# A change to a kernel

A Trainium2 kernel in Tile for eight cores. Each change is traced through the code before it is run; then its result is given, and at the end why.

## The inputs

From the reference program:

~~~python
D_MODEL = 2048
BATCH = 1
SEQ = 256
DEPTH = 1
DEC_BATCH = 1
DEC_SEQ = 512
PAST_LEN = 128
H_A = 8
DK_A = 128
DV_A = 128
W_A = H_A * DV_A
CONV_DIM = 2 * H_A * DK_A + H_A * DV_A
KCONV = 5
CHUNK = 64
H_B = 8
Q_LORA = 1536
KV_LORA = 512
D_NOPE = 128
D_ROPE = 64
DV_B = 128
W_B = H_B * DV_B
Q_BLOCK = 128
ROPE_THETA = 10000.0
EPS = 1e-6
IN_SPLITS = (CONV_DIM, W_A, H_A, H_A, H_A, H_A, Q_LORA, KV_LORA, D_ROPE, W_B, D_MODEL, D_MODEL)
N_IN = sum(IN_SPLITS)
kernel_name = 'hybrid_gdn_mla_gated_encoder'
_drawn_inputs = setup_float32
def setup_float32(seed: int = 0) -> dict:
    key = jax.random.key(0)
    ks = jax.random.split(key, 24)
    nrm = lambda k, shape, fan: jax.random.normal(k, shape, jnp.float32) * (fan ** -0.5)
    gain = lambda k, shape: 1.0 + 0.02 * jax.random.normal(k, shape, jnp.float32)
    def dt_bias(k):
        dt = jnp.exp(jax.random.uniform(k, (DEPTH, H_A), jnp.float32) * (math.log(0.1) - math.log(0.001)) + math.log(0.001))
        return dt + jnp.log(-jnp.expm1(-dt))
    def a_log(k):
        return jnp.log(jax.random.uniform(k, (DEPTH, H_A), jnp.float32, 1.0, 16.0))
    return {
        'x_prompt': jax.random.normal(ks[0], (BATCH, SEQ, D_MODEL), jnp.float32),
        'x_sample': jax.random.normal(ks[1], (DEC_BATCH, DEC_SEQ, D_MODEL), jnp.float32),
        'norm_in': gain(ks[2], (DEPTH, D_MODEL)),
        'w_in': nrm(ks[3], (DEPTH, D_MODEL, N_IN), D_MODEL),
        'conv_w': nrm(ks[4], (DEPTH, KCONV, CONV_DIM), KCONV),
        'a_log_f': a_log(ks[5]),
        'dt_bias_f': dt_bias(ks[6]),
        'a_log_b': a_log(ks[7]),
        'dt_bias_b': dt_bias(ks[8]),
        'o_norm_a': gain(ks[9], (DEPTH, DV_A)),
        'q_a_norm': gain(ks[10], (DEPTH, Q_LORA)),
        'w_q_b': nrm(ks[11], (DEPTH, Q_LORA, H_B * (D_NOPE + D_ROPE)), Q_LORA),
        'kv_a_norm': gain(ks[12], (DEPTH, KV_LORA)),
        'w_kv_b': nrm(ks[13], (DEPTH, KV_LORA, H_B * (D_NOPE + DV_B)), KV_LORA),
        'w_pa': nrm(ks[14], (DEPTH, W_A, D_MODEL), W_A),
        'w_pb': nrm(ks[15], (DEPTH, W_B, D_MODEL), W_B),
        'w_out': nrm(ks[16], (DEPTH, D_MODEL, D_MODEL), D_MODEL),
        'norm_f': gain(ks[17], (D_MODEL,)),
    }
def setup_float32(seed=0):
    import zlib
    import numpy as np
    out = dict(_drawn_inputs(seed))
    spreads = {}
    factors = {'norm_in': 5.514, 'o_norm_a': 28.193, 'q_a_norm': 8.0, 'kv_a_norm': 8.0, 'norm_f': 7.974}
    for name, (base, spread) in spreads.items():
        noise = np.random.default_rng([zlib.crc32(name.encode()), seed]).standard_normal(out[name].shape)
        drawn = base * np.exp(spread * noise) if base else spread * noise
        out[name] = __import__('jax').numpy.asarray(drawn.astype(out[name].dtype))
    for name, factor in factors.items():
        out[name] = (out[name] * factor).astype(out[name].dtype)
    return out
def setup_inputs():
    return {k: jnp.asarray(v).astype(jnp.bfloat16) for k, v in setup_float32(0).items()}
~~~

## The kernel

This version passes the check below. Parts that the changes do not touch are left out, as marked.

~~~python
from contextlib import ExitStack
import ml_dtypes
import numpy as np
from concourse import bass, mybir
from concourse.libnrt import PhysicalAddress, get_dma_mask_from_physical, logical_to_physical_core_id
BF = mybir.dt.bfloat16
F32 = mybir.dt.float32
AF = mybir.ActivationFunctionType
ALU = mybir.AluOpType
AX = mybir.AxisListType.X
ET = mybir.EngineType
GROUP = [list(range(8))]
EPS = 1e-6
NT = 6
ALL = ("core_a", "core_b", "hbm")
SEGS = ((0, 256), (256, 512))
def input_shard_spec():
    return {
        "w_q_b": (None, None, ALL),
        "w_kv_b": (None, None, ALL),
        "w_pa": (None, None, ALL),
        "w_pb": (None, None, ALL),
# ... lines 23 to 29 left out
def _consts():
    i = np.arange(128)
    tri = np.stack([(i[:, None] <= i[None, :]), (i[:, None] >= i[None, :])]).astype(np.float32)
    lv = []
    for b in (1, 2, 4, 8, 16, 32, 64):
        j, c = i[:, None], i[None, :]
        same = (j // (2 * b)) == (c // (2 * b))
        f = same & ((j // b) % 2 == 0) & ((c // b) % 2 == 1)
        lv.append(np.stack([f, f.T]))
    lv = np.stack(lv).astype(np.float32)
    pos = np.concatenate([np.arange(256), np.arange(512)]).astype(np.float32)
    inv = (10000.0 ** (-np.arange(0, 64, 2, dtype=np.float32) / 64)).astype(np.float32)
    ang = pos[:, None] * inv[None, :]
    cs = np.stack([np.cos(ang), np.sin(ang)]).astype(np.float32)
    cs = cs.reshape(2, 6, 128, 32).transpose(2, 0, 1, 3).copy()
    return tri, lv, cs
def kernel(tc, ins, outs):
    nc = tc.nc
    with ExitStack() as es:
        pid = nc.partition_id()
        R = es.enter_context(tc.sbuf_pool(name="R", bufs=1))
        C = es.enter_context(tc.sbuf_pool(name="c", bufs=1))
        W = es.enter_context(tc.sbuf_pool(name="wk", bufs=1))
        RO = es.enter_context(tc.sbuf_pool(name="rot", bufs=2))
        PS = es.enter_context(tc.psum_pool(name="ps", bufs=3))
        es.enter_context(tc.manual_schedule(engines={ET.PE, ET.Activation, ET.DVE, ET.SP}))
        _body(tc, nc, ins, outs, pid, R, C, W, RO, PS)
def _body(tc, nc, ins, outs, pid, R, C, W, RO, PS):
    bf = ml_dtypes.bfloat16
    tri_np, lv_np, cs_np = _consts()
    cb = np.concatenate([np.eye(128, dtype=np.float32), lv_np.transpose(2, 0, 1, 3).reshape(128, 14 * 128),
                         tri_np.transpose(1, 0, 2).reshape(128, 256),
                         (tri_np.transpose(1, 0, 2).reshape(128, 256) - 1) * 30000], axis=1)
    cb_d = nc.inline_tensor(cb.astype(bf))
    cf_d = nc.inline_tensor(np.concatenate([tri_np.transpose(1, 0, 2).reshape(128, 256), cs_np.reshape(128, 384)], axis=1).copy())
    w_in = ins["w_in"][0]
    V, S, G, T, SY = nc.vector, nc.scalar, nc.gpsimd, nc.tensor, nc.sync
    K = 1024
    def psum(tag, shape, dt=F32, bufs=3):
        return PS.tile(shape, dt, tag=tag, name=tag, bufs=bufs)
    zer = C.tile([128, 512], BF, name="zer")
    G.memset(zer[:], 0.0)
    xs = []
    for t in range(NT):
        off = 44 * K + t * 4 * K if t < 3 else 80 * K + 512 + (t - 3) * 4 * K
        xt = R.tile([128, 2048], BF, offset=off, name=f"x{t}")
        src = ins["x_prompt"][0, t * 128:(t + 1) * 128, :] if t < 2 else ins["x_sample"][0, (t - 2) * 128:(t - 1) * 128, :]
        SY.dma_start(out=xt[:], in_=src)
        xs.append(xt)
        if t == 2:
            ginb = C.tile([128, 16], BF, name="ginb")
            SY.dma_start(out=ginb[:], in_=ins["norm_in"].rearrange("o (k p) -> p (o k)", p=128))
        if t == 0:
            cbt = C.tile([128, 128 + 1792 + 512], BF, name="cbt")
            SY.dma_start(out=cbt[:, 0:128], in_=cb_d[:, 0:128])
    ident = cbt[:, 0:128]
    lv = cbt[:, 128:1920].rearrange("p (l d c) -> p l d c", l=7, d=2)
    trib = cbt[:, 1920:2176].rearrange("p (d c) -> p d c", d=2)
    mneg = cbt[:, 2176:2432].rearrange("p (d c) -> p d c", d=2)
    gin = C.tile([128, 16], F32, name="gin")
    def load_w(slot, off, cols=128):
        wt = R.tile([128, 16, cols], BF, offset=(24 + 4 * slot) * K, name=f"w{off}")
        SY.dma_start(out=wt[:], in_=w_in[:, bass.ds(pid * cols + off, cols)].rearrange("(k p) c -> p k c", p=128))
        return wt
    O_A, O_Q, O_R, O_GA, O_GB, O_MA, O_MB = 4096, 4128, 6176, 3072, 6240, 7264, 9312
    cw = C.tile([128, 3, 5], BF, name="cw")
    cwf = C.tile([128, 3, 5], F32, name="cwf")
    for s in range(3):
        SY.dma_start(out=cw[:, s, :], in_=ins["conv_w"][0][:, bass.ds(pid * 128 + s * 1024, 128)].rearrange("k c -> c k"))
    wk = load_w(0, 1024)
    wq_a = load_w(1, 0)
    w32 = C.tile([128, 16, 32], BF, name="w32")
    SY.dma_start(out=w32[:], in_=w_in[:, O_A:O_A + 32].rearrange("(k p) c -> p k c", p=128))
    wabr = C.tile([128, 16, 68], BF, name="wabr")
    SY.dma_start(out=wabr[:, :, 4:68], in_=w_in[:, O_R:O_R + 64].rearrange("(k p) c -> p k c", p=128))
    wv = load_w(2, 2048)
    wlat = load_w(3, O_Q, 256)
    SY.dma_start(out=cbt[:, 128:], in_=cb_d[:, 128:])
    cft = C.tile([128, 640], F32, name="cft")
    SY.dma_start(out=cft[:], in_=cf_d[:, :])
    tri = cft[:, 0:256].rearrange("p (d c) -> p d c", d=2)
    cs = cft[:, 256:640].rearrange("p (a t c) -> p a t c", a=2, t=NT)
    hp = C.tile([128, 4], F32, name="hp")
    hpb = C.tile([128, 4], BF, name="hpb")
    for n, k in enumerate(("a_log_f", "a_log_b", "dt_bias_f", "dt_bias_b")):
        SY.dma_start(out=hpb[:, n:n + 1], in_=ins[k].broadcast_to((128, 1)))
    onab = C.tile([128, 1], BF, name="onab")
    SY.dma_start(out=onab[:], in_=ins["o_norm_a"].rearrange("o p -> p o"))
    lgain = C.tile([128, 16], BF, name="lgain")
    SY.dma_start(out=lgain[:, 0:12], in_=ins["q_a_norm"].rearrange("o (k p) -> p (o k)", p=128))
    SY.dma_start(out=lgain[:, 12:16], in_=ins["kv_a_norm"].rearrange("o (k p) -> p (o k)", p=128))
    ones = C.tile([128, 128], BF, name="ones")
    G.memset(ones[:], 1.0)
    onesf = C.tile([128, 128], F32, name="onesf")
    G.memset(onesf[:], 1.0)
    pidg = nc.gpsimd.partition_id()
    raws = []
    for s in range(3):
        rw = [R.tile([128, n + 4], BF, offset=108 * K + s * 1600 + sg * 544, name=f"raw{s}{sg}") for sg, (_, n) in enumerate(SEGS)]
        for sg, (_, n) in enumerate(SEGS):
            G.memset(rw[sg][:, 0:2], 0.0)
            G.memset(rw[sg][:, n + 2:n + 4], 0.0)
        raws.append(rw)
    xnT = [R.tile([128, 16, 256], BF, offset=0, name="xnTP"), R.tile([128, 16, 512], BF, offset=8 * K, name="xnTS")]
    ss = C.tile([128, NT], F32, name="ss")
    rs = C.tile([128, NT], F32, name="rs")
    mhalf = C.tile([128, 16], F32, name="mhalf")
    G.memset(mhalf[:], -0.5)
    def rsqrt(out, in_, bias):
        if bias:
            G.tensor_scalar(out=out, in0=in_, scalar1=bias, scalar2=1.0, op0=ALU.add, op1=ALU.mult)
            in_ = out
        n = int(np.prod(out.shape[1:]))
        mh = mhalf[:, 0:n]
        if len(out.shape) == 3:
            mh = mh.rearrange("p (a b) -> p a b", a=out.shape[1])
        G.tensor_tensor(out=out, in0=in_, in1=mh, op=ALU.pow)
    R2048 = float(np.sqrt(2048.0))
    def stats(t, eng):
        junk = R.tile([128, 2048], BF, offset=(60 + 4 * (t % 3)) * K, name=f"junk{t}")
        if eng == "S":
            S.activation(out=junk[:], in_=xs[t][:], func=AF.Square, scale=1.0 / R2048, accum_out=ss[:, t:t + 1])
        else:
            V.tensor_tensor_reduce(out=junk[:], in0=xs[t][:], in1=xs[t][:], scale=1.0 / 2048, scalar=0.0,
                                   op0=ALU.mult, op1=ALU.add, accum_out=ss[:, t:t + 1])
    def scale(t, eng):
        if eng == "V":
            V.tensor_scalar(out=xs[t][:], in0=xs[t][:], scalar1=rs[:, t:t + 1], scalar2=None, op0=ALU.mult)
        else:
            G.tensor_scalar(out=xs[t][:], in0=xs[t][:], scalar1=rs[:, t:t + 1], scalar2=1.0, op0=ALU.mult, op1=ALU.mult)
    def transp(t0):
        sg = 0 if t0 == 0 else 1
        c0 = 0 if t0 < 4 else 256
        for k2 in range(8):
            pt = psum("gd", [128, 2, 256], BF)
            for kk in range(2):
                for q in range(2):
                    T.transpose(pt[:, kk, q * 128:(q + 1) * 128], xs[t0 + q][:, (2 * k2 + kk) * 128:(2 * k2 + kk + 1) * 128], ident)
            if k2 in (0, 2, 4, 6, 7):
                V.tensor_tensor(out=xnT[sg][:, 2 * k2:2 * k2 + 2, c0:c0 + 256], in0=pt[:],
                                in1=gin[:, 2 * k2:2 * k2 + 2].unsqueeze(2).broadcast_to((128, 2, 256)), op=ALU.mult)
            else:
                for kk in range(2):
                    k = 2 * k2 + kk
                    S.activation(out=xnT[sg][:, k, c0:c0 + 256], in_=pt[:, kk, :], func=AF.Copy, scale=gin[:, k:k + 1])
    def project(wt, evac, c0=0, segs=(0, 1)):
        for sg in segs:
            n = SEGS[sg][1]
            pp = psum("acc", [128, n])
            for k in range(16):
                T.matmul(pp[:], lhsT=wt[:, k, c0:c0 + 128], rhs=xnT[sg][:, k, :], start=(k == 0), stop=(k == 15))
                if k % 4 == 3:
                    if k == 15:
                        evac(pp, sg)
                    yield 4 * n / 1950.0
    def run(gen):
        for _ in gen:
            pass
    warm = C.tile([128, 1], F32, name="warm")
    S.activation(out=warm[:], in_=zer[:, 0:1], func=AF.Exp)
    stats(0, "S")
    stats(1, "V")
    rsqrt(rs[:, 0:2], ss[:, 0:2], EPS)
    stats(2, "S")
    scale(0, "V")
    scale(1, "V")
    stats(3, "V")
    rsqrt(rs[:, 2:4], ss[:, 2:4], EPS)
    V.tensor_copy(out=gin[:], in_=ginb[:])
    stats(4, "S")
    transp(0)
    scale(3, "G")
    scale(2, "V")
    stats(5, "S")
    rsqrt(rs[:, 4:6], ss[:, 4:6], EPS)
    transp(2)
    scale(5, "G")
    scale(4, "V")
    chan = [W.tile([128, 768], BF, name=f"ch{s}") for s in range(3)]
    caccs = {}
    def ev_conv(s):
        def ev(pp, sg):
            t0, n = SEGS[sg]
            raw = raws[s][sg]
            S.activation(out=raw[:, 2:n + 2], in_=pp[:], func=AF.Copy)
            if sg == 0:
                caccs[s] = R.tile([128, 768], F32, offset=(105 if s == 0 else 102) * K, name=f"cacc{s}")
            acc = caccs[s]
            V.tensor_scalar(out=acc[:, t0:t0 + n], in0=raw[:, 0:n], scalar1=cwf[:, s, 0:1], scalar2=None, op0=ALU.mult)
            for k in range(1, 5):
                V.scalar_tensor_tensor(out=acc[:, t0:t0 + n], in0=raw[:, k:k + n], scalar=cwf[:, s, k:k + 1],
                                       in1=acc[:, t0:t0 + n], op0=ALU.mult, op1=ALU.add)
        return ev
    def silu(s):
        acc = caccs[s]
        th = RO.tile([128, 768], BF, name="th", bufs=1)
        S.activation(out=th[:], in_=acc[:], func=AF.Tanh, scale=0.5)
        V.scalar_tensor_tensor(out=chan[s][:], in0=th[:], scalar=1.0, in1=acc[:], op0=ALU.add, op1=ALU.mult)
    V.tensor_copy(out=cwf[:], in_=cw[:])
    run(project(wk, ev_conv(1), segs=(0,)))
    transp(4)
    run(project(wk, ev_conv(1), segs=(1,)))
    run(project(wq_a, ev_conv(0)))
    silu(1)
    G.tensor_copy(out=wabr[:, :, 0:4].rearrange("p k (f o) -> p k f o", o=1),
                  in_=w32[:].rearrange("p k (f h) -> p k f h", f=4)[:, :, :, bass.ds(pidg, 1)])
    abr = W.tile([128, NT, 68], F32, name="abr")
    for t in range(NT):
        pp = psum("acc", [128, 68])
        xt = xnT[0][:, :, t * 128:(t + 1) * 128] if t < 2 else xnT[1][:, :, (t - 2) * 128:(t - 1) * 128]
        for k in range(16):
            T.matmul(pp[:], lhsT=xt[:, k, :], rhs=wabr[:, k, :], start=(k == 0), stop=(k == 15))
        S.activation(out=abr[:, t, :], in_=pp[:], func=AF.Copy)
    wga = load_w(0, O_GA)
    run(project(wv, ev_conv(2)))
    silu(0)
    wgb = load_w(1, O_GB)
    wq = R.tile([128, 12, 192], BF, offset=80 * K + 512, name="wq")
    SY.dma_start(out=wq[:], in_=ins["w_q_b"][0].rearrange("(k p) c -> p k c", p=128))
    wkv = R.tile([128, 4, 256], BF, offset=85 * K, name="wkv")
    SY.dma_start(out=wkv[:], in_=ins["w_kv_b"][0].rearrange("(k p) c -> p k c", p=128))
    G.tensor_tensor(out=wq[:], in0=wq[:], in1=lgain[:, 0:12].unsqueeze(2).broadcast_to((128, 12, 192)), op=ALU.mult)
    G.tensor_tensor(out=wkv[:], in0=wkv[:], in1=lgain[:, 12:16].unsqueeze(2).broadcast_to((128, 4, 256)), op=ALU.mult)
    V.tensor_copy(out=hp[:], in_=hpb[:])
    ona = C.tile([128, 1], F32, name="ona")
    V.tensor_scalar(out=ona[:], in0=onab[:], scalar1=0.5, scalar2=None, op0=ALU.mult)
    LW = 2 * 768 + 24
    lat_t = {}
    sg_t = [W.tile([128, 768], BF, name=f"sg{i}") for i in range(2)]
    gm = [W.tile([128, 768], BF, name=f"gm{m}") for m in range(4)]
    tail = {}
    def allgather(dst, src, pat="R p f -> S p R f"):
        with tc.collective(replica_groups=GROUP, shared_outs=[dst], sems=1) as cc:
            (recv,) = cc.sems
            inc = cc.remote_dma_broadcast_einops(dst, src, remote_sem=recv, repeat=pat)
            cc.wait_inc(recv, inc, acquire=[dst])
    def f_lat():
        lsendf = R.tile([128, LW // 2], F32, offset=96 * K, name="lsend")
        lsend = lsendf[:].bitcast(BF)
        sqs = [RO.tile([128, 768], BF, name="sq") for m in range(2)]
        for m in range(2):
            def ev(pp, sg, m=m):
                t0, n = SEGS[sg]
                V.tensor_copy(out=lsend[:, m * 768 + t0:m * 768 + t0 + n], in_=pp[:])
                S.activation(out=sqs[m][:, t0:t0 + n], in_=pp[:], func=AF.Square)
            yield from project(wlat, ev, c0=m * 128)
        yield 0.5
        st = psum("acc", [128, NT, 2])
        for t in range(NT):
            for m in range(2):
                T.matmul(st[:, t, m:m + 1], lhsT=sqs[m][:, t * 128:(t + 1) * 128], rhs=ones[:, 0:1], start=True, stop=True)
        V.tensor_copy(out=lsendf[:, 768:LW // 2], in_=st[:].rearrange("p t m -> p (t m)"))
        latgf = R.tile([128, 8, LW // 2], F32, offset=56 * K, name="latg")
# ... lines 283 to 285 left out
    def f_gates():
        for i, wt in enumerate((wga, wgb)):
            def ev(pp, sg, i=i):
                t0, n = SEGS[sg]
                th = RO.tile([128, 512], BF, name="thg")
                S.activation(out=th[:, 0:n], in_=pp[:], func=AF.Tanh, scale=0.5)
                V.scalar_tensor_tensor(out=sg_t[i][:, t0:t0 + n], in0=th[:, 0:n], scalar=1.0, in1=pp[:], op0=ALU.add, op1=ALU.mult)
            yield from project(wt, ev)
            if i == 0:
                V.tensor_scalar(out=sg_t[0][:], in0=sg_t[0][:], scalar1=ona[:], scalar2=None, op0=ALU.mult)
    def f_gm():
        wgm = [load_w(2, O_MB, 256)]
        for m in range(4):
            if m == 1:
                wgm.append(load_w(0, O_MA, 256))
            def ev(pp, sg, m=m):
                t0, n = SEGS[sg]
                S.activation(out=gm[m][:, t0:t0 + n], in_=pp[:], func=AF.Tanh, scale=0.5)
                V.tensor_scalar(out=gm[m][:, t0:t0 + n], in0=gm[m][:, t0:t0 + n], scalar1=0.5, scalar2=0.5, op0=ALU.mult, op1=ALU.add)
            yield from project(wgm[m // 2], ev, c0=(m % 2) * 128)
    def f_att():
        latgf = lat_t["f"]
        latg = latgf[:].rearrange("p r f -> p (r f)").bitcast(BF).rearrange("p (r f) -> p r f", r=8)
        lst = latgf[:, :, 768:LW // 2]
        lss = W.tile([128, 2, NT], F32, name="lss")
        l2 = W.tile([128, 2, 12], F32, name="l2")
        V.tensor_reduce(out=l2[:, 0, :], in_=lst[:, 0:6, :].rearrange("p r f -> p f r"), axis=AX, op=ALU.add)
        V.tensor_reduce(out=l2[:, 1, :], in_=lst[:, 6:8, :].rearrange("p r f -> p f r"), axis=AX, op=ALU.add)
        V.tensor_reduce(out=lss[:].rearrange("p a t -> p (a t)"), in_=l2[:].rearrange("p a (t m) -> p (a t) m", m=2), axis=AX, op=ALU.add)
        lrs = W.tile([128, 2, NT], F32, name="lrs")
        V.tensor_scalar(out=lss[:, 0, :], in0=lss[:, 0, :], scalar1=1.0 / 1536, scalar2=None, op0=ALU.mult)
        V.tensor_scalar(out=lss[:, 1, :], in0=lss[:, 1, :], scalar1=1.0 / 512, scalar2=None, op0=ALU.mult)
        rsqrt(lrs[:], lss[:], EPS)
        def lat(j, t):
            return latg[:, j // 2, (j % 2) * 768 + t * 128:(j % 2) * 768 + (t + 1) * 128]
        qt = R.tile([128, NT, 256], BF, offset=87 * K, name="qt")
        kt = R.tile([128, NT, 256], BF, offset=90 * K, name="kt")
        vt = R.tile([128, NT, 128], BF, offset=93 * K, name="vt")
        G.memset(qt[:, :, 192:256], 0.0)
        G.memset(kt[:, :, 192:256], 0.0)
        qpe = R.tile([128, NT, 64], F32, offset=96768, name="qpe")
# ... lines 327 to 341 left out
        for src, dst in ((abr[:, :, 4:68], kt), (qpe, qt)):
            t1, t2 = src[:, :, 0:32], src[:, :, 32:64]
            a = RO.tile([128, NT, 32], F32, name="ra", bufs=1)
            b = RO.tile([128, NT, 32], F32, name="rb", bufs=1)
# ... lines 346 to 348 left out
            a2 = RO.tile([128, NT, 32], F32, name="ra", bufs=1)
            b2 = RO.tile([128, NT, 32], F32, name="rb", bufs=1)
# ... lines 351 to 354 left out
        for n, (nm, src, c0) in enumerate((("k", kt, 0), ("q", qt, 0), ("kp", kt, 128), ("qp", qt, 128))):
# ... lines 356 to 358 left out
            dst = R.tile([128, 768], BF, offset=96 * K + 1536 * n, name=f"T{nm}")
# ... lines 360 to 365 left out
        ob = W.tile([128, 768], BF, name="ob")
        sc = float(192 ** -0.5)
        st = {}
        def scores(t):
            k0, nk = (0, 2) if t < 2 else (2, 4)
            ksl = slice(k0 * 128, (k0 + nk) * 128)
            qsl = slice(t * 128, (t + 1) * 128)
            pp = psum("acc", [128, nk * 128])
            T.matmul(pp[:], lhsT=tr["q"][:, qsl], rhs=tr["k"][:, ksl], start=True, stop=False)
            T.matmul(pp[:], lhsT=tr["qp"][:, qsl], rhs=tr["kp"][:, ksl], start=False, stop=True)
            mx = RO.tile([128, 1], F32, name="mx")
            V.reduce_max(out=mx[:], in_=pp[:], axis=AX)
            V.tensor_scalar(out=mx[:], in0=mx[:], scalar1=-sc, scalar2=None, op0=ALU.mult)
            pb = RO.tile([128, 512], BF, name="pb")
            sm = RO.tile([128, 1], F32, name="sm")
            S.activation(out=pb[:, 0:nk * 128], in_=pp[:], func=AF.Exp, scale=sc, bias=mx[:], accum_out=sm[:])
            V.reciprocal(out=sm[:], in_=sm[:])
            V.tensor_scalar(out=pb[:, 0:nk * 128], in0=pb[:, 0:nk * 128], scalar1=sm[:], scalar2=None, op0=ALU.mult)
            st[t] = (k0, nk, pb)
        def ptrans(t):
            k0, nk, pb = st[t]
            pt = psum("acc", [128, nk * 128], BF)
            for k in range(nk):
                T.transpose(pt[:, k * 128:(k + 1) * 128], pb[:, k * 128:(k + 1) * 128], ident)
            pT = RO.tile([128, 512], BF, name="pT")
            S.activation(out=pT[:, 0:nk * 128], in_=pt[:], func=AF.Copy)
            st[t] = (k0, nk, pT)
        def pv(t):
            k0, nk, pT = st[t]
            qsl = slice(t * 128, (t + 1) * 128)
            po = psum("acc", [128, 128])
            for k in range(nk):
                T.matmul(po[:], lhsT=vt[:, k0 + k, :], rhs=pT[:, k * 128:(k + 1) * 128], start=(k == 0), stop=(k == nk - 1))
            V.scalar_tensor_tensor(out=ob[:, qsl], in0=po[:], scalar=0.5, in1=sg_t[1][:, qsl], op0=ALU.mult, op1=ALU.mult)
# ... lines 400 to 409 left out
        obg = R.tile([128, 8, 768], BF, offset=80 * K + 512, name="obg")
# ... lines 411 to 431 left out
    def chain():
        yield from f_lat()
        yield from f_gates()
        yield from f_mix()
    filler = chain()
    fstate = [0.0]
    def fill(us):
        fstate[0] += us
        while fstate[0] > 0:
            c = next(filler, None)
            if c is None:
                fstate[0] = 0.0
                return
            fstate[0] -= c
    beta = W.tile([128, 2, NT], F32, name="beta")
    S.activation(out=beta[:], in_=abr[:, :, 2:4].rearrange("p t d -> p d t"), func=AF.Tanh, scale=0.5)
    V.tensor_scalar(out=beta[:], in0=beta[:], scalar1=0.5, scalar2=0.5, op0=ALU.mult, op1=ALU.add)
    xg = W.tile([128, 2, NT], F32, name="xg")
    sp = W.tile([128, 2, NT], F32, name="sp")
    for d in range(2):
        V.tensor_scalar(out=xg[:, d, :], in0=abr[:, :, d], scalar1=hp[:, 2 + d:3 + d], scalar2=None, op0=ALU.add)
    nal = W.tile([128, 2], F32, name="nal")
    S.activation(out=nal[:], in_=hp[:, 0:2], func=AF.Exp)
    S.activation(out=sp[:], in_=xg[:], func=AF.Abs)
    S.activation(out=sp[:], in_=sp[:], func=AF.Exp, scale=-1.0)
    S.activation(out=sp[:], in_=sp[:], func=AF.Ln, bias=1.0)
    V.scalar_tensor_tensor(out=xg[:], in0=xg[:], scalar=0.0, in1=sp[:], op0=ALU.max, op1=ALU.add)
    g = W.tile([128, 2, NT], F32, name="g")
    for d in range(2):
        V.tensor_scalar(out=g[:, d, :], in0=xg[:, d, :], scalar1=nal[:, d:d + 1], scalar2=-1.0, op0=ALU.mult, op1=ALU.mult)
    ghb = W.tile([128, 2, NT], BF, name="ghb")
    glo = W.tile([128, 2, NT], F32, name="glo")
    V.tensor_copy(out=ghb[:], in_=g[:])
    V.tensor_tensor(out=glo[:], in0=g[:], in1=ghb[:], op=ALU.subtract)
    ktok = W.tile([128, NT, 128], BF, name="ktok")
    qtok = W.tile([128, NT, 128], BF, name="qtok")
    vtok = W.tile([128, NT, 128], BF, name="vtok")
    kT = W.tile([128, 768], BF, name="kT")
    qT = W.tile([128, 768], BF, name="qT")
    def l2_a(s):
        sq = RO.tile([128, 768], BF, name="sq")
        V.tensor_tensor(out=sq[:], in0=chan[s][:], in1=chan[s][:], op=ALU.mult)
        return sq
    def l2_b(s, sq):
        pp = psum("gd", [128, NT])
        for t in range(NT):
            T.matmul(pp[:, t:t + 1], lhsT=sq[:, t * 128:(t + 1) * 128], rhs=ones[:, 0:1], start=True, stop=True)
        nss = W.tile([128, NT], F32, name=f"nss{s}")
        nrs = W.tile([128, NT], F32, name=f"nrs{s}")
        m = 128.0 if s == 0 else 1.0
        V.tensor_scalar(out=nss[:], in0=pp[:], scalar1=m, scalar2=4 * EPS * m, op0=ALU.mult, op1=ALU.add)
        rsqrt(nrs[:], nss[:], 0.0)
        pt = psum("gd", [128, NT, 128], BF)
        for t in range(NT):
            T.transpose(pt[:, t, :], chan[s][:, t * 128:(t + 1) * 128], ident)
        return pt, nrs
    def l2_c(s, pt, nrs):
        V.tensor_tensor(out=(qtok, ktok)[s][:], in0=pt[:], in1=nrs[:].unsqueeze(2).broadcast_to((128, NT, 128)), op=ALU.mult)
    def l2_d(s):
        src, dst = (qtok, ktok)[s], (qT, kT)[s]
        pt = psum("gd", [128, 768], BF)
        for t in range(NT):
            T.transpose(pt[:, t * 128:(t + 1) * 128], src[:, t, :], ident)
        S.activation(out=dst[:], in_=pt[:], func=AF.Copy)
    fill(6.0)
    silu(2)
# ... lines 498 to 506 left out
    l2_d(1)
    pc = psum("gd", [128, 24])
    for d in range(2):
        T.matmul(pc[:, d * 6:d * 6 + 6], lhsT=tri[:, d, :], rhs=g[:, d, :], start=True, stop=True)
    T.matmul(pc[:, 12:24], lhsT=onesf[:], rhs=g[:].rearrange("p d t -> p (d t)"), start=True, stop=True)
    gc = W.tile([128, 24], F32, name="gc")
    V.tensor_copy(out=gc[:], in_=pc[:])
    egc = W.tile([128, 24], F32, name="egc")
    S.activation(out=egc[:], in_=gc[:], func=AF.Exp)
    kd = W.tile([128, 12], F32, name="kd")
    V.tensor_tensor(out=kd[:], in0=gc[:, 12:24], in1=gc[:, 0:12], op=ALU.subtract)
    S.activation(out=kd[:], in_=kd[:], func=AF.Exp)
    fill(1.5)
    l2_d(0)
    pt = psum("gd", [128, 768], BF)
    for t in range(NT):
        T.transpose(pt[:, t * 128:(t + 1) * 128], chan[2][:, t * 128:(t + 1) * 128], ident)
    S.activation(out=vtok[:].rearrange("p t c -> p (t c)"), in_=pt[:], func=AF.Copy, scale=0.5)
    fill(1.0)
    E, qe, AT, aT, ke, kdec = {}, {}, {}, {}, {}, {}
    for d in range(2):
        E[d] = R.tile([128, 6, 128], BF, offset=44 * K + 1536 * d, name=f"E{d}")
        AT[d] = R.tile([128, 6, 128], BF, offset=47 * K + 1536 * d, name=f"AT{d}")
        aT[d] = R.tile([128, 6, 128], BF, offset=50 * K + 1536 * d, name=f"aT{d}")
        ke[d] = R.tile([128, 6, 128], BF, offset=53 * K + 1536 * d, name=f"ke{d}")
        qe[d] = R.tile([128, 6, 128], BF, offset=123 * K + 1536 * d, name=f"qe{d}")
        kdec[d] = R.tile([128, 6, 128], BF, offset=126 * K + 1536 * d, name=f"kdec{d}")
        dif = RO.tile([128, 6, 128], F32, name="dif", bufs=1)
        er = RO.tile([128, 6, 128], BF, name="er", bufs=1)
        for h in range(2):
            th_ = RO.tile([128, 3, 128], BF, name="trh")
            tl_ = RO.tile([128, 3, 128], BF, name="trl")
# ... lines 539 to 551 left out
        S.activation(out=E[d][:], in_=dif[:], func=AF.Exp)
        G.tensor_tensor(out=qe[d][:].rearrange("p t c -> p (t c)"), in0=er[:].rearrange("p t c -> p (t c)"), in1=qT[:], op=ALU.mult)
    for t0, n in ((0, 2), (2, 4)):
# ... lines 555 to 566 left out
    def masked(l, d, eng):
        bt = RO.tile([128, 6, 128], BF, name=f"bt{d}")
        eng.tensor_tensor(out=bt[:], in0=AT[d][:], in1=lv[:, l, d, :].unsqueeze(1).broadcast_to((128, 6, 128)), op=ALU.mult)
        return bt
    def half(ap, b, par):
        return ap.rearrange("p t (n two b) -> p t n two b", two=2, b=b)[:, :, :, par, :]
    U, Tm = {}, {}
    for d in range(2):
        bt = masked(0, d, V)
        U[d] = R.tile([128, 6, 128], BF, offset=114 * K + 1536 * d, name=f"U{d}")
        V.tensor_tensor(out=U[d][:], in0=ident.unsqueeze(1).broadcast_to((128, 6, 128)), in1=bt[:], op=ALU.subtract)
        pt = psum("gd", [128, 6, 128], BF)
        for u in range(6):
            T.transpose(pt[:, u, :], U[d][:, u, :], ident)
        Tm[d] = R.tile([128, 6, 128], BF, offset=117 * K + 1536 * d, name=f"Tm{d}")
        S.activation(out=Tm[d][:], in_=pt[:], func=AF.Copy)
        fill(0.6)
    bts = {(1, d): masked(1, d, (V, G)[d]) for d in range(2)}
    for l in range(1, 7):
        b = 2 ** l
        X = {}
        for d in range(2):
# ... lines 589 to 591 left out
            X[d] = RO.tile([128, 6, 128], BF, name=f"X{d}")
# ... lines 593 to 619 left out
    for d in range(2):
        nwT[d] = R.tile([128, 6, 128], BF, offset=120 * K + 1536 * d, name=f"nwT{d}")
# ... lines 622 to 627 left out
    oa = W.tile([128, 768], BF, name="oa")
    oP = [psum("ot", [128, 2, 128], bufs=2), psum("ot", [128, 4, 128], bufs=2)]
    for sg, (_, n) in enumerate(SEGS):
# ... lines 631 to 633 left out
    oss = W.tile([128, NT], F32, name="oss")
    ors = W.tile([128, NT], F32, name="ors")
    R128 = float(np.sqrt(128.0))
    def o_norm1(sg):
        t0, n = SEGS[sg]
        for t in range(t0 // 128, (t0 + n) // 128):
            junk = RO.tile([128, 128], BF, name="junko")
            S.activation(out=junk[:], in_=oP[sg][:, t - t0 // 128, :], func=AF.Square, scale=1.0 / R128, accum_out=oss[:, t:t + 1])
        c = slice(t0 // 128, (t0 + n) // 128)
        rsqrt(ors[:, c], oss[:, c], EPS)
        on = R.tile([128, n], BF, offset=102 * K + 1536 * sg, name=f"on{sg}")
        V.tensor_tensor(out=on[:].rearrange("p (t c) -> p t c", c=128), in0=oP[sg][:],
                        in1=ors[:, c].unsqueeze(2).broadcast_to((128, n // 128, 128)), op=ALU.mult)
        return on
    def o_norm2(sg, on):
        t0, n = SEGS[sg]
        pp = psum("gd", [128, n], BF)
        for u in range(n // 128):
            T.transpose(pp[:, u * 128:(u + 1) * 128], on[:, u * 128:(u + 1) * 128], ident)
        V.tensor_tensor(out=oa[:, t0:t0 + n], in0=pp[:], in1=sg_t[0][:, t0:t0 + n], op=ALU.mult)
    for step in range(4):
        act = [(ci,) + c for ci, c in enumerate(chains) if step < len(c[2])]
        vns = {}
        for ci, sg, d, tiles in act:
# ... lines 658 to 663 left out
            vn = RO.tile([128, 128], BF, name=f"vn{ci}")
# ... lines 665 to 667 left out
        for ci, sg, d, tiles in act:
# ... lines 669 to 671 left out
            if step + 1 < len(tiles):
                pS = psum("gd", [128, 128])
                T.matmul(pS[:], lhsT=kdec[d][:, t, :], rhs=vns[ci][:], start=True, stop=True)
                Sn = RO.tile([128, 128], BF, name=f"S{ci}")
# ... lines 676 to 693 left out
    oag = R.tile([128, 8, 768], BF, offset=44 * K, name="oag")
    allgather(oag[:], oa[:])
    wp = {}
    for nm in ("w_pb", "w_pa"):
        wp[nm] = R.tile([128, 8, 256], BF, offset=(114 + 4 * len(wp)) * K, name=nm)
        SY.dma_start(out=wp[nm][:], in_=ins[nm][0].rearrange("(k p) c -> p k c", p=128))
    wo = R.tile([128, 16, 256], BF, offset=122 * K, name="wo")
    SY.dma_start(out=wo[:], in_=ins["w_out"][0].rearrange("(k p) c -> p k c", p=128))
    gf = W.tile([128, 256], BF, name="gf")
    SY.dma_start(out=gf[:], in_=ins["norm_f"].rearrange("(o c) -> o c", o=1).broadcast_to((128, 256)))
    fill(1000.0)
    obg = tail["obg"]
    mb = R.tile([128, 2, 768], BF, offset=29 * K, name="mb")
    for m in range(2):
        for (t0, n) in SEGS:
# ... lines 709 to 712 left out
    xr = R.tile([128, NT, 256], BF, offset=32 * K, name="xr")
    SY.dma_start(out=xr[:, 0:2, :], in_=ins["x_prompt"][0, :, bass.ds(pid * 256, 256)].rearrange("(t p) c -> p t c", p=128))
    SY.dma_start(out=xr[:, 2:6, :], in_=ins["x_sample"][0, :, bass.ds(pid * 256, 256)].rearrange("(t p) c -> p t c", p=128))
    mgs, fins, pays = [], [], {}
    for i in range(3):
        mgs.append(R.tile([128, 8, 512], BF, offset=(56 + 8 * i) * K, name=f"mg{i}"))
        fins.append(R.tile([128, 7, 2, 129], F32, offset=i * 7232, name=f"fin{i}"))
        G.memset(fins[i][:], 0.0)
    with tc.collective(replica_groups=GROUP, shared_outs=[x[:] for x in mgs + fins], sems=6) as cc:
        for i in range(3):
            sl = slice(i * 256, (i + 1) * 256)
            ms = R.tile([128, 2, 256], BF, offset=26 * K + 1024 * i, name=f"ms{i}")
            for m in range(2):
# ... lines 726 to 728 left out
                tm = R.tile([128, 256], F32, offset=(95 + m) * K, name=f"tm{i}{m}")
                V.tensor_tensor(out=tm[:], in0=pp[:], in1=gm[2 + m][:, sl], op=ALU.mult)
                V.tensor_tensor(out=ms[:, m, :], in0=tm[:], in1=mb[:, m, sl], op=ALU.add)
            inc = cc.remote_dma_broadcast_einops(mgs[i][:], ms[:].rearrange("p m t -> p (m t)"), remote_sem=cc.sems[i], repeat="R p f -> S p R f")
            cc.wait_inc(cc.sems[i], inc, acquire=[mgs[i][:]])
        for i in range(3):
            pay = pays[i] = R.tile([128, 2, 129], F32, offset=97 * K + 1056 * i, name=f"pay{i}")
            payb = pay[:].rearrange("p t c -> p (t c)").bitcast(BF).rearrange("p (t c) -> p t c", t=2)
            for u in range(2):
# ... lines 738 to 742 left out
                y = R.tile([128, 256], F32, offset=(93 + t % 2) * K, name=f"y{t}")
                V.tensor_tensor(out=y[:], in0=pp[:], in1=xr[:, t, :], op=ALU.add)
                V.tensor_tensor(out=payb[:, u, 0:256], in0=y[:], in1=gf[:], op=ALU.mult)
                junk2 = R.tile([128, 256], BF, offset=101 * K, name=f"junk2{t}")
                S.activation(out=junk2[:], in_=y[:], func=AF.Square, accum_out=pay[:, u, 128:129])
            for arm in tc.SwitchCoreId([ET.Pool], n=128):
# ... lines 749 to 751 left out
                if rank == 0:
                    phys = [logical_to_physical_core_id(base + r, arm.node_id_4) for r in range(1, 8)]
                    n = sum(get_dma_mask_from_physical(p, dst.phys).bit_count() for p in phys)
                    cc.wait_inc(cc.sems[3 + i], n, acquire=[fins[i][:]])
                else:
                    cc.remote_dma(fins[i][:, rank - 1], pay[:], remote_sem=cc.sems[3 + i], pid=dst.pnc, routing_id=dst.rid,
                                  dma_engine_mask=get_dma_mask_from_physical(arm.pa.phys, dst.phys))
    for i in range(3):
        fss = W.tile([128, 2], F32, name=f"fss{i}")
        V.tensor_reduce(out=fss[:], in_=fins[i][:, :, :, 128].rearrange("p r t -> p t r"), axis=AX, op=ALU.add)
        V.tensor_tensor(out=fss[:], in0=fss[:], in1=pays[i][:, :, 128], op=ALU.add)
        V.tensor_scalar(out=fss[:], in0=fss[:], scalar1=1.0 / 2048, scalar2=None, op0=ALU.mult)
# ... lines 764 to 766 left out
        for u in range(2):
            t = 2 * i + u
            yo = R.tile([128, 8, 256], BF, offset=(44 + 4 * (t % 3)) * K, name=f"yo{t}")
# ... lines 770 to 774 left out
~~~

## The check

Each version is built for the chip and then run in the instruction-level simulator with its race detector on. The run must end, and the outputs must be finite and agree with the reference within bounds. A version can fail by a data race, a semaphore race, a deadlock, NaN or inf, wrong values, a read of memory that it has not written, or a refusal by the build. The simulator fills memory that was never written with NaN and refuses most reads of bytes that still belong to an earlier tile. Tile gives a tile its slot at its first write; tiles of one tag take their slots in the order in which the code first writes them, while other ready work may be reordered; a deadlock over slots is found when the kernel is built. The race detector takes semaphore waits and drains, with what follows from them, as order. Queue order serves between TensorE's matmuls and transposes, except in the row-tile case below; on another engine it does not order a compute instruction's write after an earlier compute instruction's read, whatever the distance. It also counts as data races, when nothing orders them, two engines on one PSUM bank and 32-partition quadrant, reads included; two matmuls from different row tiles of one tiling mode into one bank and quadrant; and two Pool instructions in which different Q7 cores both read or both write the same 16 partitions, the cores being counted from each operand's start partition. A wait on an engine's compute instruction covers its earlier compute instructions. Most reads of SBUF or PSUM bytes last written under another tensor's name are refused, padding included.

## Change 1, to the kernel above

~~~diff
--- before.py
+++ after.py
@@ -69,19 +69,13 @@
         return PS.tile(shape, dt, tag=tag, name=tag, bufs=bufs)
     zer = C.tile([128, 512], BF, name="zer")
     G.memset(zer[:], 0.0)
-    xs = []
-    for t in range(NT):
-        off = 44 * K + t * 4 * K if t < 3 else 80 * K + 512 + (t - 3) * 4 * K
-        xt = R.tile([128, 2048], BF, offset=off, name=f"x{t}")
-        src = ins["x_prompt"][0, t * 128:(t + 1) * 128, :] if t < 2 else ins["x_sample"][0, (t - 2) * 128:(t - 1) * 128, :]
-        SY.dma_start(out=xt[:], in_=src)
-        xs.append(xt)
-        if t == 2:
-            ginb = C.tile([128, 16], BF, name="ginb")
-            SY.dma_start(out=ginb[:], in_=ins["norm_in"].rearrange("o (k p) -> p (o k)", p=128))
-        if t == 0:
-            cbt = C.tile([128, 128 + 1792 + 512], BF, name="cbt")
-            SY.dma_start(out=cbt[:, 0:128], in_=cb_d[:, 0:128])
+    xs = R.tile([96, 2048], BF, offset=32 * K, name="xs")
+    SY.dma_start(out=xs[0:32, :], in_=ins["x_prompt"][0, bass.ds(pid * 32, 32), :])
+    SY.dma_start(out=xs[32:96, :], in_=ins["x_sample"][0, bass.ds(pid * 64, 64), :])
+    cbt = C.tile([128, 128 + 1792 + 512], BF, name="cbt")
+    SY.dma_start(out=cbt[:, 0:128], in_=cb_d[:, 0:128])
+    ginb = C.tile([128, 16], BF, name="ginb")
+    SY.dma_start(out=ginb[:], in_=ins["norm_in"].rearrange("o (k p) -> p (o k)", p=128))
     ident = cbt[:, 0:128]
     lv = cbt[:, 128:1920].rearrange("p (l d c) -> p l d c", l=7, d=2)
     trib = cbt[:, 1920:2176].rearrange("p (d c) -> p d c", d=2)
@@ -92,16 +86,69 @@
         SY.dma_start(out=wt[:], in_=w_in[:, bass.ds(pid * cols + off, cols)].rearrange("(k p) c -> p k c", p=128))
         return wt
     O_A, O_Q, O_R, O_GA, O_GB, O_MA, O_MB = 4096, 4128, 6176, 3072, 6240, 7264, 9312
+    wk = load_w(0, 1024)
+    wq_a = load_w(1, 0)
     cw = C.tile([128, 3, 5], BF, name="cw")
     cwf = C.tile([128, 3, 5], F32, name="cwf")
     for s in range(3):
         SY.dma_start(out=cw[:, s, :], in_=ins["conv_w"][0][:, bass.ds(pid * 128 + s * 1024, 128)].rearrange("k c -> c k"))
-    wk = load_w(0, 1024)
-    wq_a = load_w(1, 0)
     w32 = C.tile([128, 16, 32], BF, name="w32")
     SY.dma_start(out=w32[:], in_=w_in[:, O_A:O_A + 32].rearrange("(k p) c -> p k c", p=128))
     wabr = C.tile([128, 16, 68], BF, name="wabr")
     SY.dma_start(out=wabr[:, :, 4:68], in_=w_in[:, O_R:O_R + 64].rearrange("(k p) c -> p k c", p=128))
+    ones = C.tile([128, 128], BF, name="ones")
+    G.memset(ones[:], 1.0)
+    onesf = C.tile([128, 128], F32, name="onesf")
+    G.memset(onesf[:], 1.0)
+    pidg = nc.gpsimd.partition_id()
+    raws = []
+    for s in range(3):
+        rw = [R.tile([128, n + 4], BF, offset=108 * K + s * 1600 + sg * 544, name=f"raw{s}{sg}") for sg, (_, n) in enumerate(SEGS)]
+        for sg, (_, n) in enumerate(SEGS):
+            G.memset(rw[sg][:, 0:2], 0.0)
+            G.memset(rw[sg][:, n + 2:n + 4], 0.0)
+        raws.append(rw)
+    xg = [R.tile([128, 8, 4, 96], BF, offset=6 * K * j, name=f"xg{j}") for j in range(4)]
+    ss = C.tile([96, 2], F32, name="ss")
+    rs = C.tile([96, 1], F32, name="rs")
+    def xn(sg, k):
+        return xg[k // 4][:, :, k % 4, 0:32] if sg == 0 else xg[k // 4][:, :, k % 4, 32:96]
+    mhalf = C.tile([128, 16], F32, name="mhalf")
+    G.memset(mhalf[:], -0.5)
+    def rsqrt(out, in_, bias):
+        if bias:
+            G.tensor_scalar(out=out, in0=in_, scalar1=bias, scalar2=1.0, op0=ALU.add, op1=ALU.mult)
+            in_ = out
+        n = int(np.prod(out.shape[1:]))
+        mh = mhalf[0:out.shape[0], 0:n]
+        if len(out.shape) == 3:
+            mh = mh.rearrange("p (a b) -> p a b", a=out.shape[1])
+        G.tensor_tensor(out=out, in0=in_, in1=mh, op=ALU.pow)
+    R2048 = float(np.sqrt(2048.0))
+    warm = C.tile([128, 1], F32, name="warm")
+    S.activation(out=warm[:], in_=zer[:, 0:1], func=AF.Exp)
+    junk = [R.tile([96, 1024], BF, offset=(60 + 2 * j) * K, name=f"junk{j}") for j in range(2)]
+    S.activation(out=junk[0][:], in_=xs[:, 0:1024], func=AF.Square, scale=1.0 / R2048, accum_out=ss[:, 0:1])
+    V.tensor_tensor_reduce(out=junk[1][:], in0=xs[:, 1024:2048], in1=xs[:, 1024:2048], scale=1.0 / 2048, scalar=0.0,
+                           op0=ALU.mult, op1=ALU.add, accum_out=ss[:, 1:2])
+    V.scalar_tensor_tensor(out=rs[:], in0=ss[:, 0:1], scalar=EPS, in1=ss[:, 1:2], op0=ALU.add, op1=ALU.add)
+    rsqrt(rs[:], rs[:], 0.0)
+    V.tensor_copy(out=gin[:], in_=ginb[:])
+    xsend = [R.tile([128, 4, 96], BF, offset=64 * K + 768 * j, name=f"xsend{j}") for j in range(4)]
+    with tc.collective(replica_groups=GROUP, shared_outs=[x[:] for x in xg], sems=4) as cc:
+        for j in range(4):
+            V.tensor_scalar(out=xs[:, j * 512:(j + 1) * 512], in0=xs[:, j * 512:(j + 1) * 512], scalar1=rs[:], scalar2=None, op0=ALU.mult)
+            pt = psum("gd", [128, 4, 96], BF)
+            for kk in range(4):
+                T.transpose(pt[:, kk, :], xs[:, (4 * j + kk) * 128:(4 * j + kk + 1) * 128], ident[0:96, 0:96])
+            for kk in range(2):
+                k = 4 * j + kk
+                S.activation(out=xsend[j][:, kk, :], in_=pt[:, kk, :], func=AF.Copy, scale=gin[:, k:k + 1])
+            V.tensor_tensor(out=xsend[j][:, 2:4, :], in0=pt[:, 2:4, :],
+                            in1=gin[:, 4 * j + 2:4 * j + 4].unsqueeze(2).broadcast_to((128, 2, 96)), op=ALU.mult)
+            inc = cc.remote_dma_broadcast_einops(xg[j][:].rearrange("p r k t -> p r (k t)"), xsend[j][:].rearrange("p k t -> p (k t)"),
+                                                 remote_sem=cc.sems[j], repeat="R p f -> S p R f")
+            cc.wait_inc(cc.sems[j], inc, acquire=[xg[j][:]])
     wv = load_w(2, 2048)
     wlat = load_w(3, O_Q, 256)
     SY.dma_start(out=cbt[:, 128:], in_=cb_d[:, 128:])
@@ -118,66 +165,12 @@
     lgain = C.tile([128, 16], BF, name="lgain")
     SY.dma_start(out=lgain[:, 0:12], in_=ins["q_a_norm"].rearrange("o (k p) -> p (o k)", p=128))
     SY.dma_start(out=lgain[:, 12:16], in_=ins["kv_a_norm"].rearrange("o (k p) -> p (o k)", p=128))
-    ones = C.tile([128, 128], BF, name="ones")
-    G.memset(ones[:], 1.0)
-    onesf = C.tile([128, 128], F32, name="onesf")
-    G.memset(onesf[:], 1.0)
-    pidg = nc.gpsimd.partition_id()
-    raws = []
-    for s in range(3):
-        rw = [R.tile([128, n + 4], BF, offset=108 * K + s * 1600 + sg * 544, name=f"raw{s}{sg}") for sg, (_, n) in enumerate(SEGS)]
-        for sg, (_, n) in enumerate(SEGS):
-            G.memset(rw[sg][:, 0:2], 0.0)
-            G.memset(rw[sg][:, n + 2:n + 4], 0.0)
-        raws.append(rw)
-    xnT = [R.tile([128, 16, 256], BF, offset=0, name="xnTP"), R.tile([128, 16, 512], BF, offset=8 * K, name="xnTS")]
-    ss = C.tile([128, NT], F32, name="ss")
-    rs = C.tile([128, NT], F32, name="rs")
-    mhalf = C.tile([128, 16], F32, name="mhalf")
-    G.memset(mhalf[:], -0.5)
-    def rsqrt(out, in_, bias):
-        if bias:
-            G.tensor_scalar(out=out, in0=in_, scalar1=bias, scalar2=1.0, op0=ALU.add, op1=ALU.mult)
-            in_ = out
-        n = int(np.prod(out.shape[1:]))
-        mh = mhalf[:, 0:n]
-        if len(out.shape) == 3:
-            mh = mh.rearrange("p (a b) -> p a b", a=out.shape[1])
-        G.tensor_tensor(out=out, in0=in_, in1=mh, op=ALU.pow)
-    R2048 = float(np.sqrt(2048.0))
-    def stats(t, eng):
-        junk = R.tile([128, 2048], BF, offset=(60 + 4 * (t % 3)) * K, name=f"junk{t}")
-        if eng == "S":
-            S.activation(out=junk[:], in_=xs[t][:], func=AF.Square, scale=1.0 / R2048, accum_out=ss[:, t:t + 1])
-        else:
-            V.tensor_tensor_reduce(out=junk[:], in0=xs[t][:], in1=xs[t][:], scale=1.0 / 2048, scalar=0.0,
-                                   op0=ALU.mult, op1=ALU.add, accum_out=ss[:, t:t + 1])
-    def scale(t, eng):
-        if eng == "V":
-            V.tensor_scalar(out=xs[t][:], in0=xs[t][:], scalar1=rs[:, t:t + 1], scalar2=None, op0=ALU.mult)
-        else:
-            G.tensor_scalar(out=xs[t][:], in0=xs[t][:], scalar1=rs[:, t:t + 1], scalar2=1.0, op0=ALU.mult, op1=ALU.mult)
-    def transp(t0):
-        sg = 0 if t0 == 0 else 1
-        c0 = 0 if t0 < 4 else 256
-        for k2 in range(8):
-            pt = psum("gd", [128, 2, 256], BF)
-            for kk in range(2):
-                for q in range(2):
-                    T.transpose(pt[:, kk, q * 128:(q + 1) * 128], xs[t0 + q][:, (2 * k2 + kk) * 128:(2 * k2 + kk + 1) * 128], ident)
-            if k2 in (0, 2, 4, 6, 7):
-                V.tensor_tensor(out=xnT[sg][:, 2 * k2:2 * k2 + 2, c0:c0 + 256], in0=pt[:],
-                                in1=gin[:, 2 * k2:2 * k2 + 2].unsqueeze(2).broadcast_to((128, 2, 256)), op=ALU.mult)
-            else:
-                for kk in range(2):
-                    k = 2 * k2 + kk
-                    S.activation(out=xnT[sg][:, k, c0:c0 + 256], in_=pt[:, kk, :], func=AF.Copy, scale=gin[:, k:k + 1])
     def project(wt, evac, c0=0, segs=(0, 1)):
         for sg in segs:
             n = SEGS[sg][1]
             pp = psum("acc", [128, n])
             for k in range(16):
-                T.matmul(pp[:], lhsT=wt[:, k, c0:c0 + 128], rhs=xnT[sg][:, k, :], start=(k == 0), stop=(k == 15))
+                T.matmul(pp[:], lhsT=wt[:, k, c0:c0 + 128], rhs=xn(sg, k), start=(k == 0), stop=(k == 15))
                 if k % 4 == 3:
                     if k == 15:
                         evac(pp, sg)
@@ -185,26 +178,6 @@
     def run(gen):
         for _ in gen:
             pass
-    warm = C.tile([128, 1], F32, name="warm")
-    S.activation(out=warm[:], in_=zer[:, 0:1], func=AF.Exp)
-    stats(0, "S")
-    stats(1, "V")
-    rsqrt(rs[:, 0:2], ss[:, 0:2], EPS)
-    stats(2, "S")
-    scale(0, "V")
-    scale(1, "V")
-    stats(3, "V")
-    rsqrt(rs[:, 2:4], ss[:, 2:4], EPS)
-    V.tensor_copy(out=gin[:], in_=ginb[:])
-    stats(4, "S")
-    transp(0)
-    scale(3, "G")
-    scale(2, "V")
-    stats(5, "S")
-    rsqrt(rs[:, 4:6], ss[:, 4:6], EPS)
-    transp(2)
-    scale(5, "G")
-    scale(4, "V")
     chan = [W.tile([128, 768], BF, name=f"ch{s}") for s in range(3)]
     caccs = {}
     def ev_conv(s):
@@ -226,21 +199,30 @@
         S.activation(out=th[:], in_=acc[:], func=AF.Tanh, scale=0.5)
         V.scalar_tensor_tensor(out=chan[s][:], in0=th[:], scalar=1.0, in1=acc[:], op0=ALU.add, op1=ALU.mult)
     V.tensor_copy(out=cwf[:], in_=cw[:])
-    run(project(wk, ev_conv(1), segs=(0,)))
-    transp(4)
-    run(project(wk, ev_conv(1), segs=(1,)))
-    run(project(wq_a, ev_conv(0)))
+    acc4 = {(s, sg): psum("acc" if s else "gd", [128, n]) for s in (1, 0) for sg, (_, n) in enumerate(SEGS)}
+    V.tensor_copy(out=cwf[:], in_=cw[:])
+    for j in range(4):
+        for s, wt in ((1, wk), (0, wq_a)):
+            for sg in range(2):
+                for k in range(4 * j, 4 * j + 4):
+                    T.matmul(acc4[s, sg][:], lhsT=wt[:, k, :], rhs=xn(sg, k), start=(k == 0), stop=(k == 15))
+                if j == 3:
+                    ev_conv(s)(acc4[s, sg], sg)
     silu(1)
     G.tensor_copy(out=wabr[:, :, 0:4].rearrange("p k (f o) -> p k f o", o=1),
                   in_=w32[:].rearrange("p k (f h) -> p k f h", f=4)[:, :, :, bass.ds(pidg, 1)])
     abr = W.tile([128, NT, 68], F32, name="abr")
-    for t in range(NT):
-        pp = psum("acc", [128, 68])
-        xt = xnT[0][:, :, t * 128:(t + 1) * 128] if t < 2 else xnT[1][:, :, (t - 2) * 128:(t - 1) * 128]
+    araw = R.tile([96, 8, 68], F32, offset=56 * K, name="araw")
+    for r in range(8):
+        pp = psum("acc", [96, 68])
         for k in range(16):
-            T.matmul(pp[:], lhsT=xt[:, k, :], rhs=wabr[:, k, :], start=(k == 0), stop=(k == 15))
-        S.activation(out=abr[:, t, :], in_=pp[:], func=AF.Copy)
+            T.matmul(pp[:], lhsT=xg[k // 4][:, r, k % 4, :], rhs=wabr[:, k, :], start=(k == 0), stop=(k == 15))
+        S.activation(out=araw[:, r, :], in_=pp[:], func=AF.Copy)
     wga = load_w(0, O_GA)
+    for a in range(4):
+        SY.dma_start(out=abr[32 * a:32 * a + 32, 0:2, :], in_=araw[0:32, a:8:4, :])
+    for a in range(2):
+        SY.dma_start(out=abr[64 * a:64 * a + 64, 2:6, :], in_=araw[32:96, a:8:2, :])
     run(project(wv, ev_conv(2)))
     silu(0)
     wgb = load_w(1, O_GB)
@@ -446,19 +428,19 @@
     beta = W.tile([128, 2, NT], F32, name="beta")
     S.activation(out=beta[:], in_=abr[:, :, 2:4].rearrange("p t d -> p d t"), func=AF.Tanh, scale=0.5)
     V.tensor_scalar(out=beta[:], in0=beta[:], scalar1=0.5, scalar2=0.5, op0=ALU.mult, op1=ALU.add)
-    xg = W.tile([128, 2, NT], F32, name="xg")
+    xgt = W.tile([128, 2, NT], F32, name="xgt")
     sp = W.tile([128, 2, NT], F32, name="sp")
     for d in range(2):
-        V.tensor_scalar(out=xg[:, d, :], in0=abr[:, :, d], scalar1=hp[:, 2 + d:3 + d], scalar2=None, op0=ALU.add)
+        V.tensor_scalar(out=xgt[:, d, :], in0=abr[:, :, d], scalar1=hp[:, 2 + d:3 + d], scalar2=None, op0=ALU.add)
     nal = W.tile([128, 2], F32, name="nal")
     S.activation(out=nal[:], in_=hp[:, 0:2], func=AF.Exp)
-    S.activation(out=sp[:], in_=xg[:], func=AF.Abs)
+    S.activation(out=sp[:], in_=xgt[:], func=AF.Abs)
     S.activation(out=sp[:], in_=sp[:], func=AF.Exp, scale=-1.0)
     S.activation(out=sp[:], in_=sp[:], func=AF.Ln, bias=1.0)
-    V.scalar_tensor_tensor(out=xg[:], in0=xg[:], scalar=0.0, in1=sp[:], op0=ALU.max, op1=ALU.add)
+    V.scalar_tensor_tensor(out=xgt[:], in0=xgt[:], scalar=0.0, in1=sp[:], op0=ALU.max, op1=ALU.add)
     g = W.tile([128, 2, NT], F32, name="g")
     for d in range(2):
-        V.tensor_scalar(out=g[:, d, :], in0=xg[:, d, :], scalar1=nal[:, d:d + 1], scalar2=-1.0, op0=ALU.mult, op1=ALU.mult)
+        V.tensor_scalar(out=g[:, d, :], in0=xgt[:, d, :], scalar1=nal[:, d:d + 1], scalar2=-1.0, op0=ALU.mult, op1=ALU.mult)
     ghb = W.tile([128, 2, NT], BF, name="ghb")
     glo = W.tile([128, 2, NT], F32, name="glo")
     V.tensor_copy(out=ghb[:], in_=g[:])
~~~

### Trace

1. Hunks in order.
- Hunk 1: six x tiles become one `xs` [96,2048] at 32K.
- Hunk 2: `wk`, `wq_a`, constants, `raws` and `rsqrt` move up. New `xg[j]` [128,8,4,96], `junk`, `xsend` and a four-semaphore collective. Tag "gd" gets four `pt`.
- Hunk 3: old stats, scale and transp go; `project` reads `xn(sg, k)`.
- Hunk 4: the old startup sequence goes.
- Hunk 5: `acc4` holds two "acc" and two "gd" tiles; `abr` is built through `araw` and six DMAs.
- Hunk 6: the W tile `xg` becomes `xgt`.

2. Placement. `xs` takes 4096 B, 32K to 36K. `wk` is 24K to 28K, `wq_a` 28K to 32K, `wv` 32K to 36K, `wlat` 36K to 44K. `xg[j]` is 8*4*96*2 = 6144 B, so four fill 0 to 24K exactly, as `xnT` did. Only `wv` meets `xs`. Does it land too soon? `wv = load_w(2, 2048)` is written after the collective block, so the address dependency makes it wait for the last transpose of `xs`. SP issues in order, and everything those transposes need (`xs`, `cbt[:,0:128]`, `ginb`) was issued on SP earlier. No cycle there.

3. Statistics. ACT puts the sum over columns 0:1024 divided by 2048 in `ss[:,0:1]`; DVE puts the other half in `ss[:,1:2]`. `scalar_tensor_tensor` gives (ss0 + EPS) + ss1, and `rsqrt(rs[:], rs[:], 0.0)` skips the bias branch and raises to -0.5 with `mhalf[0:96, 0:1]`. Shapes agree at [96,1]. All 96 rows of `xs` are written: 0:32 from the prompt (8*32 = 256) and 32:96 from the sample (8*64 = 512). The two-input DVE instruction starts both inputs at partition 0, so the quadrant hazard that the Trainium skill's Vector engine page describes does not arise.

4. Transposes. For j=0, kk=0 the input is `xs[:, 0:128]`, [96,128]; the identity is [96,96] and the output `pt[:, 0, :]` is [128,96] bf16. Slices start at bytes 0, 192, 384, 576, each 4-byte aligned with an even count, the case in which the Trainium skill's PSUM page says each element lands at its own address. j=3, kk=3 reads columns 1920:2048, the end. ACT evacuates kk 0 and 1, DVE kk 2 and 3, with gains `gin[:, 4j..4j+3]`. Could the two readers collide in one bank? They access one `pt` tensor, and the framework serializes two engines on one bank within a tensor. Every byte of `xsend[j]` is written.

5. Exchange. Destination view [128,8,384], source [128,384], the same form as `oag` with `oa`. Each j has its own semaphore, `cc.sems[j]`, so increments of one chunk cannot meet another's wait. Can cores wait in a ring? Each core sends chunk j before it waits for chunk j, and chunk j+1 follows on every core alike, so j=0 through j=3 each complete. `xg` is listed in `shared_outs` and acquired at each wait. `xsend` occupies 64K to 67K.

6. Later owner of those bytes: `latg` at 56K is 8*780*4 = 24960 B, so it covers `junk`, `xsend` and `araw` (56K, 2176 B). Could a peer's latent packet land while `xsend` or `araw` is still being read? `latg` is the shared output of a later collective; its readiness must follow the local accesses to those bytes. The `araw` readers are ordinary DMAs tracked by address. The `xsend` readers are remote sends whose local completion has to enter the same dependency; the printed lines do reuse a send buffer already, `lsend` at 96K under `T{nm}` at 96K. That supports tracked send completion, but the internals of the collective are not printed. This remains a modest residual risk.

7. Token order. `xn(0, k)` is [128, 8, 32], element r, t at r*384 + (k%4)*96 + t; the column is r*32+t, the prompt token. `xn(1, k)` gives r*64+t. Both total 256 and 512, matching `pp` and one bank. For k=0, 5 and 15 the chunk is 0, 1 and 3, local index 0, 1 and 3; the weight index is the same k, and sent row p of chunk k is feature k*128+p. The 3-D moving operand against a 2-D output has equal element counts; partitions come from dim 0 alone, as the hardware needs.

8. `acc4`. Tag "acc" gives s=1 two of three slots; "gd" gives s=0 two of three. Can the four `pt` block them? `pt` 3 reuses `pt` 0's slot after its evacuation. The `acc4` "gd" tiles, first written on trip j=0, take the slots of `pt` 1 and 2, whose readers ran earlier and need nothing from `acc4`. No deadlock. Each group starts at k=0 and stops at k=15 in a bank of its own, so the interleaved groups cannot clear each other's bits: the Trainium skill's PSUM page limits the clear to the one bank. `ev_conv` runs after k=15 for each tile, sg 0 first, so `caccs[s]` exists for sg 1. `cacc1` 102K to 105K and `cacc0` 105K to 108K are disjoint. The doubled `V.tensor_copy(out=cwf[:]...)` writes the same values.

9. `abr`. For r=0..7, lhsT is [128,96], out [96,68] in one bank. ACT fills all of `araw`. Prompt: token r*32+i has t = r//4 and partition (r%4)*32+i; `araw[0:32, a:8:4, :]` takes r = a, a+4 into t = 0, 1. Sample: token r*64+i has t = r//2 and partition (r%2)*64+i; `a:8:2` takes four r into t = 2..5. a=3 ends at partition 128 and a=1 of the sample ends at 128, so every `abr` element is written. Source and destination shapes are [32,2,68] and [64,4,68]. fp32 to fp32 needs no cast, so an SP issue is legal. `beta` and `f_att` read `abr` after these DMAs in code order.

10. Names. The dict-free list `xg` must survive to the filler's `project` calls; the rename to `xgt` prevents the old W tile from shadowing it, since `xn` is a closure over `xg`. `fins` at 0 to 21.2K overwrites `xg` only after `fill(1000.0)`. Left-out parts of `f_lat`, `f_att`, `f_mix` and `input_shard_spec` are not judged; the old code already read full `x_prompt` and `x_sample` on each core.

11. Weighing. Indices, slots, semaphores and operand shapes all close. The riskiest new access is the remote writing of `latg` over `xsend`; the `shared_outs=[dst]` handshake of `allgather` is the line that closes it, provided send completion is tracked. Lesser doubts are the strided slice `a:8:4` and the 3-D rhs. The forecast is a pass.

Verdict before the run: it passes the check (chance of passing: 77 in 100).

### Result

The version passed the check.

## Why change 1 passed

A near version was refused by the build:

~~~text
AssertionError: matmul: the stationary operand (lhsT) lowers to [[3072, 128], [384, 4], [1, 32]], which must be a [K, M] pattern with exactly one free dimension (got 3 dims including the partition dim); slice or rearrange lhsT so its free dims merge (the compiler back end: "RHS AP can only have one free dimension")
~~~

From that version to this one:

~~~diff
--- before.py
+++ after.py
@@ -213,10 +213,15 @@
                   in_=w32[:].rearrange("p k (f h) -> p k f h", f=4)[:, :, :, bass.ds(pidg, 1)])
     abr = W.tile([128, NT, 68], F32, name="abr")
-    for t in range(NT):
-        pp = psum("acc", [128, 68])
+    araw = R.tile([96, 8, 68], F32, offset=56 * K, name="araw")
+    for r in range(8):
+        pp = psum("acc", [96, 68])
         for k in range(16):
-            T.matmul(pp[:], lhsT=xn(0, k)[:, 4 * t:4 * t + 4] if t < 2 else xn(1, k)[:, 2 * t - 4:2 * t - 2], rhs=wabr[:, k, :], start=(k == 0), stop=(k == 15))
-        S.activation(out=abr[:, t, :], in_=pp[:], func=AF.Copy)
+            T.matmul(pp[:], lhsT=xg[k // 4][:, r, k % 4, :], rhs=wabr[:, k, :], start=(k == 0), stop=(k == 15))
+        S.activation(out=araw[:, r, :], in_=pp[:], func=AF.Copy)
     wga = load_w(0, O_GA)
+    for a in range(4):
+        SY.dma_start(out=abr[32 * a:32 * a + 32, 0:2, :], in_=araw[0:32, a:8:4, :])
+    for a in range(2):
+        SY.dma_start(out=abr[64 * a:64 * a + 64, 2:6, :], in_=araw[32:96, a:8:2, :])
     run(project(wv, ev_conv(2)))
     silu(0)
@@ -424,17 +429,17 @@
     S.activation(out=beta[:], in_=abr[:, :, 2:4].rearrange("p t d -> p d t"), func=AF.Tanh, scale=0.5)
     V.tensor_scalar(out=beta[:], in0=beta[:], scalar1=0.5, scalar2=0.5, op0=ALU.mult, op1=ALU.add)
-    xg = W.tile([128, 2, NT], F32, name="xg")
+    xgt = W.tile([128, 2, NT], F32, name="xgt")
     sp = W.tile([128, 2, NT], F32, name="sp")
     for d in range(2):
-        V.tensor_scalar(out=xg[:, d, :], in0=abr[:, :, d], scalar1=hp[:, 2 + d:3 + d], scalar2=None, op0=ALU.add)
+        V.tensor_scalar(out=xgt[:, d, :], in0=abr[:, :, d], scalar1=hp[:, 2 + d:3 + d], scalar2=None, op0=ALU.add)
     nal = W.tile([128, 2], F32, name="nal")
     S.activation(out=nal[:], in_=hp[:, 0:2], func=AF.Exp)
-    S.activation(out=sp[:], in_=xg[:], func=AF.Abs)
+    S.activation(out=sp[:], in_=xgt[:], func=AF.Abs)
     S.activation(out=sp[:], in_=sp[:], func=AF.Exp, scale=-1.0)
     S.activation(out=sp[:], in_=sp[:], func=AF.Ln, bias=1.0)
-    V.scalar_tensor_tensor(out=xg[:], in0=xg[:], scalar=0.0, in1=sp[:], op0=ALU.max, op1=ALU.add)
+    V.scalar_tensor_tensor(out=xgt[:], in0=xgt[:], scalar=0.0, in1=sp[:], op0=ALU.max, op1=ALU.add)
     g = W.tile([128, 2, NT], F32, name="g")
     for d in range(2):
-        V.tensor_scalar(out=g[:, d, :], in0=xg[:, d, :], scalar1=nal[:, d:d + 1], scalar2=-1.0, op0=ALU.mult, op1=ALU.mult)
+        V.tensor_scalar(out=g[:, d, :], in0=xgt[:, d, :], scalar1=nal[:, d:d + 1], scalar2=-1.0, op0=ALU.mult, op1=ALU.mult)
     ghb = W.tile([128, 2, NT], BF, name="ghb")
     glo = W.tile([128, 2, NT], F32, name="glo")
~~~

The easiest place to break was the `abr` product, where the gathered activations are the stationary operand. `xg[j]` is [128, 8, 4, 96], so the 128 tokens of one tile lie in runs of 32 or 64 with a step of 384 elements. The near version passed `xn(0, k)[:, 4 * t:4 * t + 4]` as lhsT. The message prints it as `[[3072, 128], [384, 4], [1, 32]]`: two free dimensions, where lhsT must have exactly one. That rule comes from the message.

This version uses `lhsT=xg[k // 4][:, r, k % 4, :]`, one run of 96 tokens of source core r. The product goes to `araw`, and six DMAs put the rows in order: `a:8:4` sends r to t = r // 4 at partition 32 * (r % 4), and `a:8:2` sends r to t = 2 + r // 2 at partition 64 * (r % 2). `xn(sg, k)` stays with two free dimensions as the moving operand, which this passing run accepts.

The rename to `xgt` closes a second fault of the near version, not run: rebinding `xg` before `fill(6.0)` would give later `project` calls, through `xn`, the small W tile.

On a chip. No chip run of this version is shown, and a pass in the simulator leaves that open.

The trace in hindsight. Steps 7 to 10 carried the pass. Step 9 gave lhsT as "[128,96]" and checked every row, but never tested the one-free-dimension rule that separates the versions; step 7 asked about the moving operand instead. Step 9's "t = r//2" for the sample counts from the sample's first tile; in `abr` the index is 2 + r // 2, as its own "t = 2..5" says. Step 10 rightly closed the rename. Step 5 speaks of a core that waits between chunks, but `cc.wait_inc` here only declares the count and holds no engine; what waits is the later access to `xg[j]`, first the matmuls of chunk j.

Step 2 is false in "Only `wv` meets `xs`": `load_w(2, O_MB, 256)` covers 32K to 40K and `xr` starts at 32K too, both later than `wv`.

Step 6's handshake and send completion were guesses about unprinted internals. The passing run, in the simulator, leaves no reported race there and settles step 11's doubts over `a:8:4` and the rhs.

To carry over. When a change makes gathered, segmented activations a matmul's lhsT, check that the slice merges into one free dimension, separately from its use as rhs; and check that no later assignment rebinds a name a closure still reads.
